# Encoder layer with two attentions and a top-4 mixture of experts

A Trainium2 kernel in Tile, and a series of changes to it. Each change is traced through the code, then its result is given.

The first block, under a manual schedule, computes two attention branches, the gated merge, the first layer norm and the router, with PE writing PSUM and S and V emptying it. The second block walks 32 experts: the sync queue streams weights through 20 slots of `big`, PE forms the gate, up and down products, and `combine` adds the gated rows of every expert but the last into the four PSUM banks `acc[tt][dh]`. The last expert has its own tail, which splits the down product into two column halves and begins the second layer norm while the rest is still being summed. If any expert has more than `CAP` tokens, a conditional block runs the surplus tokens and stores the output again through `final`. The framework generates the semaphores from the tiles each instruction reads and writes, and a tile's slot passes on when its last accessor has finished.

## The inputs

The reference program's inputs, by name, type and shape:

~~~text
x: float32 [1, 256, 1024]
w_in: float32 [1, 1024, 5120]
b_in: float32 [1, 5120]
lambda_q1: float32 [1, 64]
lambda_k1: float32 [1, 64]
lambda_q2: float32 [1, 64]
lambda_k2: float32 [1, 64]
subln_g: float32 [1, 128]
w_proj_a: float32 [1, 512, 1024]
w_proj_b: float32 [1, 512, 1024]
w_out: float32 [1, 1024, 1024]
b_out: float32 [1, 1024]
ln1_g: float32 [1, 1024]
ln1_b: float32 [1, 1024]
w_router: float32 [1, 1024, 32]
b_router: float32 [1, 32]
w_up: float32 [1, 32, 1024, 2048]
b_up: float32 [1, 32, 2048]
w_down: float32 [1, 32, 1024, 1024]
b_down: float32 [1, 32, 1024]
ln2_g: float32 [1, 1024]
ln2_b: float32 [1, 1024]
~~~

## The kernel

This version passes the check below. Parts that the changes do not touch are left out, as marked.

~~~python
import math
from contextlib import ExitStack
import numpy as np
import concourse.bass as bass
import concourse.tile as tile
from concourse import mybir
from concourse._compat import with_exitstack
F32 = mybir.dt.float32
F32R = mybir.dt.float32r
BF16 = mybir.dt.bfloat16
I32 = mybir.dt.int32
AF = mybir.ActivationFunctionType
ALU = mybir.AluOpType
PSUM = bass.MemoryType.PSUM
DRAM = bass.MemoryType.DRAM
P = 128
D = 1024
T = 256
NT = T // P
KD = D // P
NE = 32
TOPK = 4
CAP = 64
HD = 64
FE = 1024
ALPHA = 2.0 ** 0.25
LAM0 = 0.8 - 0.6 * math.exp(0.0)
EPS = 1e-5
LIMIT = 7.0
SWA = 1.702
BIG = 3.0e38
SLOPES = (2.0 ** (-8.0 * np.arange(1, 13) / 12.0)).astype(np.float32)
IDX_A = (0, 1, 3, 4, 6, 7, 9, 10)
IDX_B = (2, 5, 8, 11)
C_ID, C_TRI, C_IO, C_DIST, C_NLC = 0, 128, 256, 384, 896
C_SEL = 1408
C_ALL = 1440
def constants():
    c = np.zeros((P, C_ALL), np.float32)
    p = np.arange(P)
    c[:, C_ID:C_ID + P] = np.eye(P)
    c[:, C_TRI:C_TRI + P] = (p[:, None] < p[None, :])
    c[:, C_IO:C_IO + P] = (p % CAP + 1)[None, :]
    c[:, C_SEL:] = (p[:, None] % NE == np.arange(NE)[None, :])
    t = np.arange(T)
    d = np.abs(t[:, None] - t[None, :])
    n = (d <= 64).astype(int) + (d % 4 == 0) + (d % 16 == 0)
    nlc = np.where(n > 0, -np.log(np.maximum(n, 1)), 1e30)
    for tt in range(NT):
        c[:, C_DIST + tt * T:C_DIST + (tt + 1) * T] = d[tt * P:(tt + 1) * P]
        c[:, C_NLC + tt * T:C_NLC + (tt + 1) * T] = nlc[tt * P:(tt + 1) * P]
    return c
def bcast(ap, n, inner):
    return bass.AP(tensor=ap.tensor, offset=ap.offset, ap=[[0, n], [1, inner]])
@with_exitstack
def encoder(ctx, tc, x, xt, w_mix, b_in, lam, b_out, ln1b, ln2g, ln2b, cols, b_r, w_ex, w_last, b_up, b_dn,
            cst, out):
    nc = tc.nc
    V, S, G, PE = nc.vector, nc.scalar, nc.gpsimd, nc.tensor
    big = ctx.enter_context(tc.tile_pool(name="big", bufs=1))
    const = ctx.enter_context(tc.tile_pool(name="const", bufs=1))
    small = ctx.enter_context(tc.tile_pool(name="small", bufs=2))
    moe = ctx.enter_context(tc.tile_pool(name="moe", bufs=1))
    SLOTS = ("a0", "qa", "qb", "tab", "v", "pt", "p", "gbc", "oa", "ob", "ga", "bup", "gb", "s0", "s1", "s2", "w0", "w1",
             "x0", "x1")
    def slot(n, dt=F32):
        return big.tile([P, 2048], dt, name=f"r_{n}", tag=f"r_{n}")
    def part(t, lo, n, a):
        return t[:, lo:lo + n].rearrange("p (a b) -> p a b", a=a)
    ident = const.tile([P, P], F32, name="ident")
    io1 = const.tile([P, P], F32, name="io1")
    ones = const.tile([P, P], F32, name="ones")
    V.memset(ones, 1.0)
    epsc = const.tile([P, 1], F32, name="epsc")
    V.memset(epsc, EPS)
    sel = const.tile([P, NE], BF16, name="sel")
    bupp = const.tile([P, 2 * FE], BF16, name="bupp")
    x1 = const.tile([P, NT, D], F32, name="x1")
    posm = const.tile([P, NT, NE], F32, name="posm")
    gat = const.tile([P, NT, NE], F32, name="gat")
    gatT = const.tile([NE + 1, NT, P], F32, name="gatT")
    cnti = const.tile([P, NE + 1], I32, name="cnti")
    here = {}
    stream = [("g", 0), ("u", 0)]
    for e in range(NE):
        stream += [(("g", e + 1), ("d", e), ("u", e + 1)), (("d", e),)][e == NE - 1]
    stream = [(b, e, m) for b, e in stream for m in range(4)]
    def load():
        n = len(here)
        b, e, m = stream[n]
        r = slot(SLOTS[n % len(SLOTS)])
        here[b, e, m] = part(r, 0, 2048, 2)
        c = 1024 if n == len(stream) - 1 else 2048
        src = w_last[m] if (b, e) == ("d", NE - 1) else w_ex[e, 4 * "gud".index(b) + m]
        for i in range(0, 2048, c):
            nc.sync.dma_start(r[:, i:i + c], src[:, i:i + c])
    def weights(b, e):
        while (b, e, 3) not in here:
            load()
        return lambda k: here[b, e, k // 2][:, k % 2]
    with ExitStack() as c1:
        c1.enter_context(tc.manual_schedule())
        psm = c1.enter_context(tc.tile_pool(name="psm", bufs=4, space=PSUM))
        pss = c1.enter_context(tc.tile_pool(name="pss", bufs=1, space=PSUM))
        pst = c1.enter_context(tc.tile_pool(name="pst", bufs=2, space=PSUM))
        xraw = x1.rearrange("p a (c t) -> p (a c) t", t=T)
        xtv = xt.rearrange("(k p) t -> p k t", p=P)
        sl = [slot(n) for n in ("s0", "s1", "s2")]
        slabs = {}
        def load_slab(n, c=2048):
            slabs[n] = sl[n % 3]
            for i in range(0, 2048, c):
                nc.sync.dma_start(slabs[n][:, i:i + c], w_mix[n, :, i:i + c])
        slabs[0] = sl[0]
        for k in range(0, 4, 2):
            nc.sync.dma_start(xraw[:, k:k + 2], xtv[:, k:k + 2])
            nc.sync.dma_start(slabs[0][:, k * 512:(k + 2) * 512], w_mix[0, :, k * 512:(k + 2) * 512])
        nc.sync.dma_start(xraw[:, 4:], xtv[:, 4:])
        bcol = const.tile([P, 73], F32, name="bcol")
        S.dma_start(bcol, cols[:, 0:73])
        load_slab(1)
        v = part(slot("v"), 0, 2048, NT)
        tb = slot("tab")
        dist, nlc, vbc = (part(tb, a, b, NT) for a, b in ((0, 512), (512, 512), (1024, 1024)))
# ... lines 125 to 128 left out
        nbq = const.tile([P, 41], F32, name="nbq")
        V.tensor_scalar(nbq, bcol[:, :41], -0.125, None, op0=ALU.mult)
        g08 = const.tile([P, 1], F32, name="g08")
# ... lines 132 to 149 left out
        def at(n, f, *a):
            hooks.setdefault(n, []).append((f, a))
        def next_piece(n):
            for f, a in hooks.pop(n - 1, ()):
                f(*a)
            if n + 3 < 28 * 4:
                split(n + 3)
            return pieces_in.pop(n)
        def products_f(os, n):
            for i in range(4):
                w = next_piece(n + i)
                for j in range(2):
                    for a in range(2):
# ... lines 163 to 167 left out
                        else:
                            PE.matmul(os[j], h, x2, start=i == 0 and a == 0, stop=False)
                            PE.matmul(os[j][:, :T], l, x2[:, :T], start=False, stop=False)
        def products_t(os, n, data, ks, last):
            for i, k in enumerate(ks):
                w = next_piece(n + i)
                for tt in range(NT):
                    h, l = data(k, tt)
                    PE.matmul(os[tt], h, w[:, :512], start=k == 0, stop=False)
                    PE.matmul(os[tt], h, w[:, 512:], start=False, stop=False)
                    PE.matmul(os[tt], l, w[:, :512], start=False, stop=k == last)
        def products_q(o, w, i, tt):
            for a in range(2):
                k = 2 * i + a
                (h, l), wh, wl = merged(k, tt), w[:, a * 256:(a + 1) * 256], w[:, 512 + a * 256:512 + (a + 1) * 256]
                PE.matmul(o, h, wh, start=k == 0, stop=False)
                PE.matmul(o, h, wl, start=False, stop=False)
                PE.matmul(o, l, wh, start=False, stop=k == KD - 1)
        def banks():
            return [psm.tile([P, 512], F32, name="pt", tag="mm") for _ in range(2)]
# ... lines 188 to 190 left out
        def x_of(k, tt):
            return xhl[k][:, tt * P:(tt + 1) * P], xhl[k][:, T + tt * P:T + (tt + 1) * P]
# ... lines 193 to 218 left out
        def turn(name, ts):
            count[name] = count.get(name, -1) + 1
            return ts[count[name] % len(ts)]
        oT = [part(slot(n, F32R), 0, 2048, 8) for n in ("oa", "ob")]
        ob = moe.tile([P, 4, T], F32, name="ob", tag="y")
        def table(head, masked):
            t = turn("tab", tabs_)
            if masked:
                S.activation(t, dist, AF.Copy, scale=float(SLOPES[head]))
                G.tensor_add(t, t, nlc)
            else:
                S.activation(t, dist, AF.Copy, scale=float(SLOPES[head]))
            return t
        def softmaxes(b, c, tabs):
            sc = pss.tile([P, 2, NT, T], F32, name="sc")
# ... lines 234 to 237 left out
            nm = small.tile([P, 4], F32, name="nm")
            z = small.tile([P, 4], F32, name="z")
            ps = []
            for j in range(2):
                p = turn("p", ps_)
                for tt in range(NT):
                    i = 2 * j + tt
                    s = moe.tile([P, T], F32, name="s", tag=("gc", "sg", "at", "y2")[i])
# ... lines 246 to 249 left out
            rz = small.tile([P, 4], F32, name="rz")
# ... lines 251 to 253 left out
        def transposed(p, e):
            tp = pst.tile([P, NT, T], F32, name="pt", tag="tp")
            for st in range(NT):
                for tt in range(NT):
                    PE.transpose(tp[:, st, tt * P:(tt + 1) * P], p[:, tt, st * P:(st + 1) * P], ident)
            t = turn("pT", pTs)
            (S.copy if e is S else V.tensor_copy)(t, tp)
            return t
        def scaled_a(hp):
            ps, rz = held[0, hp]
            for j in range(2):
                V.tensor_scalar(ps[j][:, 0], ps[j][:, 0], rz[:, 2 * j:2 * j + 1], None, op0=ALU.mult)
                S.activation(ps[j][:, 1], ps[j][:, 1], AF.Copy, scale=rz[:, 2 * j + 1:2 * j + 2])
        def turned_a(hp):
            held[0, hp] = [transposed(p, e) for p, e in zip(held[0, hp][0], (S, V))]
        def values_a(hp):
            pts = held.pop((0, hp))
            pv = psm.tile([P, 512], F32, name="pv", tag="mm")[:, :T]
            for st in range(NT):
                for j in range(2):
                    c = (2 * hp + j) * HD
                    PE.matmul(pv[j * HD:(j + 1) * HD], v[:, st, c:c + HD], pts[j][:, st], start=st == 0,
                              stop=st == NT - 1)
            S.copy(oT[0][:, hp], pv)
            V.tensor_sub(oT[0][:, 4 + hp], pv, oT[0][:, hp].bitcast(F32))
        def scaled_b(h):
            (p1, p2), rz = held[1, h]
            nl2 = small.tile([P, 2], F32, name="nl2")
            V.tensor_scalar(nl2, rz[:, 2:4], nlam, None, op0=ALU.mult)
            for tt in range(NT):
                S.activation(p2[:, tt], p2[:, tt], AF.Copy, scale=nl2[:, tt:tt + 1])
                V.scalar_tensor_tensor(p1[:, tt], p1[:, tt], rz[:, tt:tt + 1], p2[:, tt], op0=ALU.mult, op1=ALU.add)
        def turned_b(h):
            held[1, h] = transposed(held[1, h][0][0], S)
        def values_b(h):
            dT = held.pop((1, h))
            pv = psm.tile([P, 512], F32, name="pv", tag="mm")[:, :T]
            c = 512 + h * P
            for st in range(NT):
                PE.matmul(pv, v[:, st, c:c + P], dT[:, st], start=st == 0, stop=st == NT - 1)
            S.copy(ob[:, h], pv)
        def squares_b():
            sq = part(rp, 0, 1024, 4)
            ms = pst.tile([P, 512], F32, name="pt", tag="tp")
            for h in range(4):
                S.activation(sq[:, h], ob[:, h], AF.Square)
                for tt in range(NT):
                    i = 2 * h + tt
                    PE.matmul(ms[:, i:i + 1], sq[:, h, tt * P:(tt + 1) * P], ones[:, 0:1], start=True, stop=True)
            S.activation(rq, ms[:, 0:8], AF.Sqrt, bias=epsc, scale=1.0 / P)
            V.reciprocal(rq, rq)
        def subln_b():
            rb = pss.tile([P, 8, P], F32, name="sc")
            for i in range(8):
                PE.matmul(rb[:, i], rq[:, i:i + 1].to_broadcast([P, P]), ident, start=True, stop=True)
            for h in range(4):
                V.scalar_tensor_tensor(ob[:, h], ob[:, h], g08, rb[:, 2 * h:2 * h + 2].rearrange("p a b -> p (a b)"),
                                       op0=ALU.mult, op1=ALU.mult)
            S.copy(oT[1][:, 0:4], ob)
            V.tensor_sub(oT[1][:, 4:8], ob, oT[1][:, 0:4].bitcast(F32))
        rq = small.tile([P, 8], F32, name="rq")
        lamt = moe.tile([P, 4, HD], F32, name="lamt", tag="oh", bufs=2)
        wr = moe.tile([P, KD, NE], F32, name="wr", tag="ot", bufs=2)
        trif = moe.tile([P, P], F32, name="trif", tag="ot", bufs=2)
        brr = small.tile([1, NE], F32, name="brr")
        def small_loads():
            nc.sync.dma_start(tb[:, 0:1024], cst[:, C_DIST:C_DIST + 1024])
            nc.sync.dma_start(ident, cst[:, C_ID:C_ID + P])
            nc.sync.dma_start(vbc[:, 1], bcast(b_in[2560:3072], P, 512))
            nc.sync.dma_start(lamt.rearrange("p a b -> p (a b)"), bcast(lam, P, 4 * HD))
        def more_loads():
            nc.sync.dma_start(wr.rearrange("p a b -> p (a b)"), cols[:, 73:73 + KD * NE])
            nc.sync.dma_start(brr, b_r[None, :])
            nc.sync.dma_start(trif, cst[:, C_TRI:C_TRI + P])
            nc.sync.dma_start(io1, cst[:, C_IO:C_IO + P])
            nc.sync.dma_start(sums, cst[:, C_SEL:])
        def x_loads():
            for tt in range(NT):
                nc.sync.dma_start(xs[:, tt], x[tt * P:(tt + 1) * P])
            nc.sync.dma_start(bo, bcast(b_out, P, D))
        def gate_rows():
            nc.sync.dma_start(gbc, bcast(b_in[3072:5120], P, 2048))
        def lambdas():
            lp = moe.tile([P, 2, HD], F32, name="lp", tag="og")
            V.tensor_mul(lp, lamt[:, 0:2], lamt[:, 2:4])
            ls = small.tile([P, 2], F32, name="ls")
            V.tensor_reduce(ls, lp, axis=mybir.AxisListType.X, op=ALU.add)
            le = small.tile([P, 2], F32, name="le")
            S.activation(le, ls, AF.Exp)
            V.tensor_sub(nlam, le[:, 1:2], le[:, 0:1])
            V.tensor_scalar(nlam, nlam, -LAM0, None, op0=ALU.add)
        bup = slot("bup")
        bias_ops = []
        def bias_loads():
            G.memset(sel[NE:2 * NE], 0.0)
            for i in range(4):
                q = slice(i * NE, (i + 1) * NE)
                nc.sync.dma_start(bup[q], b_up)
                if i != 1:
                    G.tensor_copy(sel[q], ident[q, q])
            for m in range(8):
                c = slice(m * 256, (m + 1) * 256)
                bias_ops.append(lambda c=c: G.tensor_copy(bupp[:, c], bup[:, c]))
                for h in (slice(2 * NE, P), slice(3 * NE, P)):
                    bias_ops.append(lambda c=c, h=h: G.tensor_sub(bup[h, c], bup[h, c], bupp[h, c]))
                    bias_ops.append(lambda c=c, h=h: G.tensor_copy(bupp[h, c], bup[h, c]))
        def bias_op():
            if bias_ops:
                bias_ops.pop(0)()
        xs = x1
        bo = moe.tile([P, D], F32, name="bo", tag="xe0")
        def residual_in(tt):
            V.scalar_tensor_tensor(xs[:, tt], xs[:, tt], ALPHA, bo, op0=ALU.mult, op1=ALU.add)
        def gate_sigmoids():
            S.activation(gates[0], gates[0], AF.Sigmoid)
            S.activation(gates[1][:, :, 0:512], gates[1][:, :, 0:512], AF.Sigmoid)
        wrg = const.tile([P, KD, NE], F32, name="wrg")
        sums = const.tile([P, NE], F32, name="sums")
        lgb = const.tile([1, NE], F32, name="lgb")
        csm = const.tile([P, NE], F32, name="csm")
        lgbb = const.tile([P, NE], F32, name="lgbb")
        ones16 = const.tile([P, P], BF16, name="ones16")
        tri16 = const.tile([P, P], BF16, name="tri16")
        def router_parts(i):
# ... lines 378 to 381 left out
            elif i == 1:
                pl = pst.tile([P, 512], F32, name="pt", tag="tp")
# ... lines 384 to 391 left out
            else:
                pl = pst.tile([P, 512], F32, name="pt", tag="tp")
                PE.matmul(pl[:, 64:64 + NE], ones[0:1], lgb, start=True, stop=True)
                V.tensor_copy(lgbb, pl[:, 64:64 + NE])
        nlam = const.tile([P, 1], F32, name="nlam")
        def x_parts(k):
            q, xr = slice(k % 4, k % 4 + 2), xraw[:, k:k + 2]
            S.copy(xs2[k // 4][:, q, :T], xr)
            V.tensor_sub(xs2[k // 4][:, q, T:], xr, xs2[k // 4][:, q, :T].bitcast(F32))
        dummy = small.tile([P, 1], F32, name="dummy")
        tables = {}
        def tables_a(hp):
            tables[0, hp] = [table(IDX_A[2 * hp + j], True) for j in range(2)]
        def table_b(h):
            tables[1, h] = [table(IDX_B[h], False)] * 2
        def scores(b, c):
            softmaxes(b, c, tables.pop((b, c)))
# ... lines 409 to 442 left out
        def merged(k, tt):
            return mh[:, k, tt * P:(tt + 1) * P], ml[:, k, tt * P:(tt + 1) * P]
# ... lines 445 to 454 left out
        def merged_turned(h, tts):
            for tt in tts:
                tp = pst.tile([P, 4, P], F32, name="pt", tag="tp")
                for k in range(4):
                    PE.transpose(tp[:, k], gates[1][:, tt, (4 * h + k) * P:(4 * h + k + 1) * P], ident)
                o = slice(4 * h, 4 * h + 4), slice(tt * P, (tt + 1) * P)
                S.copy(mh[:, o[0], o[1]], tp)
                V.tensor_sub(ml[:, o[0], o[1]], tp, mh[:, o[0], o[1]].bitcast(F32))
# ... lines 463 to 469 left out
        st = const.tile([P, NT, 4, 6], F32, name="st")
        lgq = pss.tile([P, NT, 512], F32, name="lgq", tag="sc")
        lgp = lgq[:, :, P:P + NE]
        lq = const.tile([P, NT, P], F32, name="lq")
        def turned_x(u, tt, xT):
            tp = pst.tile([P, 2, P], F32, name="pt", tag="tp")
            for j in range(2):
                PE.transpose(tp[:, j], xs[:, tt, (2 * u + j) * P:(2 * u + j + 1) * P], ident)
            S.copy(xT[:, tt], tp)
        def logits(u, tt, xT):
            for j in range(2):
                k = 2 * u + j
                g = slice(k % 4 * NE, (k % 4 + 1) * NE)
                if u < 3:
                    PE.matmul(lgq[g, tt, :P], wrg[:, k], xT[:, tt, j], start=k < 4, stop=k >= 2)
                else:
                    PE.matmul(lgp[:, tt], xT[:, tt, j], wrg[:, k], start=False, stop=j == 1)
        def summed(u, tt, py):
            xq = xs[:, tt, u * 256:(u + 1) * 256]
            V.tensor_add(xq, py[tt], xq)
            V.bn_stats(st[:, tt, u], xq)
        mv = small.tile([P, NT, 2], F32, name="mv")
        rs = small.tile([P, NT], F32, name="rs")
        ri = small.tile([P, NT], F32, name="ri")
        nmr = small.tile([P, NT], F32, name="nmr")
        lg = const.tile([P, NT, NE], F32, name="lg")
        top = const.tile([P, NT, 8], F32, name="top")
        nv1 = small.tile([P, NT], F32, name="nv1")
        rep = const.tile([P, NT, NE], F32, name="rep")
        ex = const.tile([P, NT, NE], F32, name="ex")
        s16 = const.tile([P, NT, NE], BF16, name="s16")
        zs = small.tile([P, NT], F32, name="zs")
        V.memset(top, BIG)
        def stats(tt):
            V.bn_aggr(mv[:, tt], st[:, tt].rearrange("p a b -> p (a b)"))
            S.activation(rs[:, tt:tt + 1], mv[:, tt, 1:2], AF.Sqrt, bias=epsc, scale=1.0)
            V.reciprocal(ri[:, tt:tt + 1], rs[:, tt:tt + 1])
        def normed(tt):
            t = slice(tt, tt + 1)
            V.scalar_tensor_tensor(nmr[:, t], mv[:, tt, 0:1], -1.0, ri[:, t], op0=ALU.mult, op1=ALU.mult)
            for q in range(2):
                c = slice(q * 512, (q + 1) * 512)
                S.activation(x1[:, tt, c], xs[:, tt, c], AF.Identity, bias=nmr[:, t], scale=ri[:, t])
        def largest(tt):
            V.scalar_tensor_tensor(lg[:, tt], lgp[:, tt], ri[:, tt:tt + 1], lgbb, op0=ALU.mult, op1=ALU.add)
            t8 = small.tile([P, 8], F32, name="t8")
            V.max(t8, lg[:, tt])
            V.tensor_copy(top[:, tt, :TOPK], t8[:, :TOPK])
            V.match_replace(rep[:, tt], top[:, tt], lg[:, tt], -BIG)
            V.tensor_scalar(s16[:, tt], rep[:, tt], -1e38, None, op0=ALU.is_lt)
        xTs = [moe.tile([P, NT, 2, P], F32, name="xT", tag=t) for t in ("gc", "sg", "at", "y2")]
        def both(f, u):
            for tt in range(NT):
                f(u, tt, xTs[u])
        def logit_sums():
            for tt in range(NT):
                PE.matmul(lgp[:, tt], lq[:, tt], sums, start=True, stop=False)
# ... lines 527 to 544 left out
        def quarter(tt, i):
            products_q(py[tt], pieces[i], i, tt)
# ... lines 547 to 571 left out
        rk = pst.tile([P, 512], F32, name="pt", tag="tp")
# ... lines 573 to 581 left out
    def onehot(pos):
        oh = moe.tile([P, NT, 2, CAP], F32, name="oh", tag="oh", bufs=2)
        sh = [P, NT, 2, CAP]
        V.tensor_tensor(oh, io1[:, :].rearrange("p (a b) -> p a b", a=2)[:, None].to_broadcast(sh),
                        pos[:, :, :, None].to_broadcast(sh), op=ALU.is_equal)
        return oh
    def gather_half(ps, oh, xe, h, tag="m"):
        px = ps.tile([P, 4, P], F32, name="px", tag=tag)
        for k in range(4):
            for tt in range(NT):
                PE.matmul(px[:, k], x1[:, tt, (4 * h + k) * P:(4 * h + k + 1) * P],
                          oh[:, tt].rearrange("p a b -> p (a b)"), start=tt == 0, stop=tt == NT - 1)
        for k in range(4):
            f = 41 + 4 * h + k
            S.activation(xe[:, 4 * h + k], px[:, k], AF.Identity, bias=bcol[:, f + 8:f + 9], scale=bcol[:, f:f + 1])
    def gates_of(ps, oh, i, g):
        sh = [P, NT, 2, CAP]
        og = moe.tile([P, NT, 2, CAP], F32, name="og", tag="og")
        V.tensor_mul(og, oh[:, :, i:i + 1].to_broadcast(sh), g[:, :, None, None].to_broadcast(sh))
        po = ps.tile([P, NT, P], F32, name="po", tag="m")
        for tt in range(NT):
            PE.transpose(po[:, tt], og[:, tt].rearrange("p a b -> p (a b)"), ident)
        ot = moe.tile([P, NT, P], F32, name="ot", tag="ot", bufs=2)
        V.tensor_copy(ot, po)
        return ot
    def up(ps, tag, xe, i, w, bias, o, hooks=()):
        pu = ps.tile([P, 512], F32, name="p" + tag)
# ... lines 609 to 618 left out
    def gate(pg):
        gc = moe.tile([P, 512], F32, name="gc", tag="gc")
        V.tensor_scalar(gc, pg, LIMIT, None, op0=ALU.min)
        sg = moe.tile([P, 512], F32, name="sg", tag="sg")
        S.activation(sg, gc, AF.Sigmoid, scale=SWA)
        V.tensor_mul(sg, sg, gc)
        return sg
    def glu(pu, sg):
        uc = moe.tile([P, 512], F32, name="uc", tag="gc")
        V.tensor_scalar(uc, pu, LIMIT, -LIMIT, op0=ALU.min, op1=ALU.max)
        V.scalar_tensor_tensor(uc, uc, 1.0, sg, op0=ALU.add, op1=ALU.mult)
        return uc
    def turned(ps, a):
        pa = ps.tile([P, 4, P], F32, name="pa", tag="m")
        for j in range(4):
            PE.transpose(pa[:, j], a[:, j * P:(j + 1) * P], ident)
        at = moe.tile([P, 4, P], F32, name="at", tag="at")
        S.copy(at, pa)
        return at
    def down(ps, at, w):
        pd = ps.tile([P, 512], F32, name="pd")
        for k in range(KD):
            for dh in range(2):
                PE.matmul(pd[dh * CAP:(dh + 1) * CAP], at[:, k % 4, k // 4 * CAP:(k // 4 + 1) * CAP],
                          w(k)[:, dh * 512:(dh + 1) * 512], start=k == 0, stop=k == KD - 1)
        y = moe.tile([P, 512], F32, name="y2", tag="y2")
        S.copy(y, pd)
        return y
    def routed(o, tt, dh, ot, y, start, stop):
        q = slice(dh * CAP, (dh + 1) * CAP)
        PE.matmul(o, ot[q, tt], y[q], start=start, stop=stop)
    with ExitStack() as c2:
        acc_ps = c2.enter_context(tc.tile_pool(name="acc_ps", bufs=1, space=PSUM, reuse_waits="tile"))
        ps = c2.enter_context(tc.tile_pool(name="ps", bufs=1, space=PSUM, reuse_waits="tile"))
        acc = [[acc_ps.tile([P, 512], F32, name=f"acc{tt}{dh}") for dh in range(2)] for tt in range(NT)]
        ordered = ExitStack()
        ordered.enter_context(tc.manual_schedule())
        def softmax4():
            for tt in range(NT):
                S.activation(ex[:, tt], lg[:, tt], AF.Exp, bias=nv1[:, tt:tt + 1], scale=1.0)
            V.tensor_mul(ex, ex, s16)
            V.tensor_reduce(zs, ex, axis=mybir.AxisListType.X, op=ALU.add)
            S.activation(dummy, zs[:, 0:1], AF.Sigmoid)
            V.reciprocal(zs, zs)
            V.tensor_mul(gat, ex, zs[:, :, None].to_broadcast([P, NT, NE]))
        def counts():
            ct = ps.tile([P, NE], F32, name="ct", tag="m")
            for tt in range(NT):
                PE.matmul(ct, ones16, s16[:, tt], start=tt == 0, stop=tt == NT - 1)
            cnt = const.tile([P, NE + 1], F32, name="cnt")
            V.tensor_copy(cnt[:, :NE], ct)
            V.tensor_reduce(cnt[:, NE:], cnt[:, :NE], axis=mybir.AxisListType.X, op=ALU.max)
            V.tensor_copy(cnti, cnt)
        bdn = moe.tile([NE + 1, D], F32, name="bdn", tag="y")
        V.memset(gatT[NE:NE + 1], ALPHA)
        def down_biases():
            gt = ps.tile([P, T], F32, name="gt", tag="m")
            for tt in range(NT):
                PE.transpose(gt[:NE, tt * P:(tt + 1) * P], gat[:, tt], ident)
            V.tensor_copy(gatT[:NE], gt[:NE].rearrange("e (a b) -> e a b", a=NT))
            for tt in range(NT):
                for dh in range(2):
                    PE.matmul(acc[tt][dh], gatT[:, tt], bdn[:, dh * 512:(dh + 1) * 512], start=False, stop=False)
        def spread(c, m):
            pr = ps.tile([P, 512], F32, name="pr", tag="m")
            for k in range(4):
                PE.matmul(pr[:, k * P:(k + 1) * P], bcol[:, c + k:c + k + 1].to_broadcast([P, P]), m, start=True, stop=True)
            return pr
        def residual(dh):
            ai = moe.tile([P, P], F32, name="ai", tag="og")
            V.tensor_scalar(ai, ident, ALPHA, None, op0=ALU.mult)
            pr = spread(41 + 4 * dh, ai)
            xg = moe.tile([P, NT, 512], F32, name="xg", tag="y")
            for tt in range(NT):
                V.tensor_mul(xg[:, tt], x1[:, tt, dh * 512:(dh + 1) * 512], pr)
                PE.matmul(acc[tt][dh], ident, xg[:, tt], start=False, stop=False)
        def bias_of(e):
            def bias(o, c):
                PE.matmul(o, sel[:, e:e + 1].to_broadcast([P, CAP]), bupp[:, c:c + 512], start=True, stop=False)
            return bias
        xes, ohs, ots, ys, acts = {}, {}, {}, {}, {}
        def prepare(q):
            ohs[q] = onehot(posm[:, :, 2 * q:2 * q + 2])
            xes[q] = moe.tile([P, KD, P], F32, name="xe", tag=f"xe{q % 2}")
        def gate_of(e, hooks=()):
            acts[e] = gate(up(ps, "g", xes[e // 2], e % 2, weights("g", e), bias_of(e), 0, hooks))
        def up_of(e, hooks=()):
            acts[e] = glu(up(ps, "u", xes[e // 2], e % 2, weights("u", e), bias_of(e), FE, hooks), acts[e])
        def turn_of(e):
            acts[e] = turned(ps, acts[e])
        def down_of(e):
            ys[e] = down(ps, acts.pop(e), weights("d", e))
        def gates_for(e):
            ots[e] = gates_of(ps, ohs[e // 2], e % 2, gat[:, :, e])
        def combine(e):
            ot, y = ots.pop(e), ys.pop(e)
            for tt in range(NT):
                for dh in range(2):
                    routed(acc[tt][dh], tt, dh, ot, y, e == 0, e == NE - 1)
        prepare(0)
        for h in range(2):
            gather_half(ps, ohs[0], xes[0], h, ("m", "pd")[h])
        softmax4()
        S.dma_start(bdn[:NE], b_dn)
        S.dma_start(bdn[NE:], ln1b[None, :])
        gate_of(0, {3: counts})
        up_of(0, {3: lambda: gates_for(0)})
        for e in range(NE):
            n = e + 1
            nq = n // 2 + 1
            more = n % 2 and nq < NE // 2
            def first(n=n, nq=nq):
                prepare(nq)
                gather_half(ps, ohs[nq], xes[nq], 0)
            if n < NE:
                hooks = {5: lambda e=e: turn_of(e)}
                if more:
                    hooks[1] = first
                if n == NE - 1:
                    rows2, fo = part(slot(SLOTS[4]), 0, 2048, 2), part(slot(SLOTS[5]), 0, 2048, 2)
                    gb2 = moe.tile([2, 512], F32, name="gb2", tag="y")
                    for j, r in enumerate((ln2g, ln2b)):
                        S.dma_start(gb2[j:j + 1], r[None, 0:512])
                    def rows(j, dh):
                        S.copy(rows2[:, j, dh * 512:(dh + 1) * 512], spread(57 + 8 * j + 4 * dh, ident))
                    for k, a in zip((1, 2, 3, 4), ((0, 0), (0, 1), (1, 0), (1, 1))):
                        hooks[k] = lambda a=a: rows(*a)
                gate_of(n, hooks)
            else:
                S.activation(dummy, ots[e][:, 0, 0:1], AF.Sqrt, bias=epsc, scale=0.0)
                turn_of(e)
            if e < NE - 1:
                down_of(e)
            if n < NE:
                hooks = {2: lambda e=e: combine(e), 6: lambda n=n: gates_for(n)}
                if more:
                    hooks[4] = lambda nq=nq: gather_half(ps, ohs[nq], xes[nq], 1)
# ... lines 756 to 759 left out
                residual((e - 17) // 2)
            if e == 3:
                most = nc.values_load(cnti[0:1, NE:NE + 1], min_val=0, max_val=T)
        at, ot = acts.pop(NE - 1), ots.pop(NE - 1)
        weights("d", NE - 1)
        pds = [ps.tile([P, 512], F32, name="pd2", tag=t) for t in ("pd", "pg")]
        sts = [small.tile([P, 2, 6], F32, name=f"st2{tt}") for tt in range(NT)]
        hg = moe.tile([P, NT, 512], F32, name="hg", tag="xe0")
        def last_products(m, ks):
            for k in ks:
                w = part(here["d", NE - 1, 2 * m + k // 4].rearrange("p a b -> p (a b)"), 0, 2048, 4)
                PE.matmul(pds[m][k % 2 * CAP:(k % 2 + 1) * CAP], at[:, k % 4, k // 4 * CAP:(k // 4 + 1) * CAP],
                          w[:, k % 4], start=k < 2, stop=k >= KD - 2)
        def last_sums(m):
            y = moe.tile([P, 512], F32, name="yl", tag=("y2", "gc")[m])
            S.copy(y[:, :256], pds[m][:, :256])
            V.tensor_copy(y[:, 256:], pds[m][:, 256:])
            for tt in range(NT):
                PE.matmul(acc[tt][m], ot[:, tt], y, start=False, stop=True)
        def stats(m, tt):
            V.bn_stats(sts[tt][:, m], acc[tt][m])
        last_products(0, range(KD))
        last_products(1, range(2))
        last_sums(0)
        for tt in range(NT):
            stats(0, tt)
        for tt in range(NT):
            V.tensor_mul(hg[:, tt], acc[tt][0], rows2[:, 0, :512])
        last_products(1, range(2, KD))
        last_sums(1)
        ms2 = small.tile([P, NT, 2], F32, name="ms2")
        rr = small.tile([P, NT], F32, name="rr2")
        rs = small.tile([P, NT], F32, name="rs2")
        mr = small.tile([P, NT, 2], F32, name="mr2")
        V.memset(mr, 1.0)
        mrT = moe.tile([2, NT, P], F32, name="mrT", tag="oh", bufs=2)
        dg = moe.tile([P, NT, P], F32, name="dg", tag="og")
        def scales(tt):
            t = slice(tt, tt + 1)
            stats(1, tt)
            V.bn_aggr(ms2[:, tt], sts[tt].rearrange("p a b -> p (a b)"))
            S.activation(rr[:, t], ms2[:, tt, 1:2], AF.Sqrt, bias=epsc, scale=1.0)
        def shifts(tt):
            t = slice(tt, tt + 1)
            V.reciprocal(rs[:, t], rr[:, t])
            V.scalar_tensor_tensor(mr[:, tt, 0:1], ms2[:, tt, 0:1], -1.0, rs[:, t], op0=ALU.mult, op1=ALU.mult)
            S.activation(dg[:, tt], ident, AF.Copy, scale=rs[:, t])
            tp = ps.tile([2, P], F32, name="tp2", tag="m")
            PE.transpose(tp, mr[:, tt], ident)
            pb = ps.tile([P, 512], F32, name="pb", tag=("pu", "pd")[tt])
            PE.matmul(pb, dg[:, tt], hg[:, tt], start=True, stop=False)
            S.copy(mrT[:, tt], tp)
            PE.matmul(pb, mrT[:, tt], gb2, start=False, stop=True)
            return pb
        def second(tt):
            o, h = fo[:, tt, 512:], acc[tt][1]
            V.scalar_tensor_tensor(o, h, ms2[:, tt, 0:1], rows2[:, 0, 512:], op0=ALU.subtract, op1=ALU.mult)
            V.scalar_tensor_tensor(o, o, rs[:, tt:tt + 1], rows2[:, 1, 512:], op0=ALU.mult, op1=ALU.add)
            nc.sync.dma_start(out[tt * P:(tt + 1) * P, 512:], o)
        scales(0)
        scales(1)
        pbs = [shifts(0), shifts(1)]
        for tt in range(NT):
            S.copy(fo[:, tt, :512], pbs[tt])
            S.dma_start(out[tt * P:(tt + 1) * P, :512], fo[:, tt, :512])
            second(tt)
        ordered.close()
        def final(h):
            sts = [small.tile([P, 2, 6], F32, name=f"st2{tt}") for tt in range(NT)]
            ms = small.tile([P, NT, 2], F32, name="ms2")
            rr = small.tile([P, NT], F32, name="rr2")
            rs = small.tile([P, NT], F32, name="rs2")
            for tt in range(NT):
                for i in range(2):
                    V.bn_stats(sts[tt][:, i], h[tt][i])
                V.bn_aggr(ms[:, tt], sts[tt].rearrange("p a b -> p (a b)"))
                S.activation(rr[:, tt:tt + 1], ms[:, tt, 1:2], AF.Sqrt, bias=epsc, scale=1.0)
                V.reciprocal(rs[:, tt:tt + 1], rr[:, tt:tt + 1])
                for i in range(2):
                    c = slice(i * 512, (i + 1) * 512)
                    o, r = fo[:, tt, c], rs[:, tt:tt + 1]
                    V.scalar_tensor_tensor(o, h[tt][i], ms[:, tt, 0:1], rows2[:, 0, c], op0=ALU.subtract, op1=ALU.mult)
                    V.scalar_tensor_tensor(o, o, r, rows2[:, 1, c], op0=ALU.mult, op1=ALU.add)
                    nc.sync.dma_start(out[tt * P:(tt + 1) * P, c], o)
        with tc.If(most > CAP), ExitStack() as c3:
            dr = c3.enter_context(tc.tile_pool(name="dr", bufs=1, space=DRAM))
            hs = part(slot(SLOTS[0]), 0, 2048, NT)
            for tt in range(NT):
                for i in range(2):
                    V.tensor_copy(hs[:, tt, i * 512:(i + 1) * 512], acc[tt][i])
            pg = part(slot(SLOTS[1]), 0, 2 * NE * NT, NE)
            for tt in range(NT):
                V.tensor_copy(pg[:, :, tt], posm[:, tt])
                V.tensor_copy(pg[:, :, NT + tt], gat[:, tt])
            pgd = dr.tile([P, NE, 2 * NT], F32, name="pgd")
            nc.sync.dma_start(pgd, pg)
            with tc.For_i(0, NE, 1) as e:
                n = nc.values_load(cnti[0:1, bass.ds(e, 1)], min_val=0, max_val=T)
                with tc.If(n > CAP):
                    ws = {}
                    names = iter(SLOTS[2:4] + SLOTS[6:])
                    for m in range(12):
                        r = slot(next(names))
                        ws["gud"[m // 4], m % 4] = part(r, 0, 2048, 2)
                        nc.sync.dma_start(r, w_ex[bass.ds(e, 1), m].rearrange("a p n -> p (a n)"))
                    r2 = slot(next(names))
                    rc = slot(next(names))
                    bt = r2[0:1]
                    nc.sync.dma_start(bt, b_up[bass.ds(e, 1)])
                    pc = rc[:, 0:2 * NT]
                    nc.sync.dma_start(pc, pgd[:, bass.ds(e, 1)].rearrange("p a c -> p (a c)"))
                    def bias(o, c):
                        PE.matmul(o, ones[0:1, :CAP], bt[:, c:c + 512], start=True, stop=False)
                    for m, b0 in enumerate((CAP, 3 * CAP)):
                        with tc.If(n > b0):
                            pos = small.tile([P, NT, 2], F32, name="pos")
                            for i in range(2):
                                V.tensor_scalar(pos[:, :, i], pc[:, :NT], float(-b0 - i * CAP), None, op0=ALU.add)
                            oh = onehot(pos)
                            xe = moe.tile([P, KD, P], F32, name="xe", tag="xe0")
                            for h in range(2):
                                gather_half(ps, oh, xe, h)
                            for i in range(2):
                                w = lambda b: lambda k: ws[b, k // 2][:, k % 2]
                                ot = gates_of(ps, oh, i, pc[:, NT:])
                                sg = gate(up(ps, "g", xe, i, w("g"), bias, 0))
                                a = glu(up(ps, "u", xe, i, w("u"), bias, FE), sg)
                                y = down(ps, turned(ps, a), w("d"))
                                for tt in range(NT):
                                    for dh in range(2):
                                        pc2 = ps.tile([P, 512], F32, name="pc2", tag="m")
                                        routed(pc2, tt, dh, ot, y, True, True)
                                        hv = hs[:, tt, dh * 512:(dh + 1) * 512]
                                        V.tensor_add(hv, hv, pc2)
            final([[hs[:, tt, i * 512:(i + 1) * 512] for i in range(2)] for tt in range(NT)])
_INS = ["x", "xt", "w_mix", "b_in", "lam", "b_out", "ln1_b", "ln2_g", "ln2_b",
        "cols", "b_router", "w_ex", "w_last", "b_up", "b_down", "cst"]
def kernel(**inputs):
    import concourse.bacc as bacc
    from concourse.bass_utils import run_bass_kernel_spmd
    a = {k: np.asarray(v)[0] for k, v in inputs.items()}
    a["xt"] = np.ascontiguousarray(a["x"].T)
    a["lam"] = np.concatenate([a["lambda_q1"], a["lambda_q2"], a["lambda_k1"], a["lambda_k2"]])
    rows = np.concatenate([a[k] for k in ("b_in", "subln_g", "ln1_g", "ln1_b", "ln2_g", "ln2_b")]).reshape(-1, P)
    wr = a["w_router"].reshape(KD, P, NE).transpose(1, 0, 2).reshape(P, KD * NE)
    a["cols"] = np.concatenate([rows.T, wr], axis=1)
    a["cst"] = constants()
    def tiles(w, r0, rows, columns):
        w = w[r0:r0 + rows * P].reshape(rows, P, -1, columns).transpose(2, 1, 0, 3)
        return w.reshape(-1, P, 2048)
    def wide(w):
        h = [tiles(w, r, 4, 512) for r in range(0, len(w), 512)]
        return np.stack(h, axis=1).reshape(-1, P, 2048)
    wi = a["w_in"]
    a["w_mix"] = np.concatenate(
        [wide(wi[:, 1024:1536]), tiles(wi[:, :1024], 0, KD, 256), wide(wi[:, 2560:3072]), tiles(wi[:, 1536:2560], 0, KD, 256)]
        + [wide(wi[:, 3072:])]
        + [wide(a[w][:, h * 512:(h + 1) * 512]) for h in range(2) for w in ("w_proj_a", "w_proj_b")]
        + [wide(a["w_out"][:, :512]), tiles(a["w_out"][:, 512:], 0, KD, 256)])
    up = a["w_up"].reshape(NE, 4, 2, P, 2, FE).transpose(0, 4, 1, 3, 2, 5).reshape(NE, 8, P, 2048)
    dn = a["w_down"].reshape(NE, 4, 2, P, D).transpose(0, 1, 3, 2, 4).reshape(NE, 4, P, 2048)
    a["w_ex"] = np.concatenate([up, dn], axis=1)
    a["w_last"] = wide(a["w_down"][NE - 1])
    nc = bacc.Bacc("TRN2", target_bir_lowering=False, num_devices=1)
    arrays, args = {}, []
    for name in _INS:
        v = np.ascontiguousarray(a[name])
        arrays["in_" + name] = v
        args.append(nc.dram_tensor("in_" + name, v.shape, mybir.dt.from_np(v.dtype), kind="ExternalInput").ap())
    o = nc.dram_tensor("out_0", (T, D), F32, kind="ExternalOutput").ap()
    with tile.TileContext(nc) as tc:
        encoder(tc, *args, o)
    r = run_bass_kernel_spmd(nc, [arrays], core_ids=[0])
    return r.results[0]["out_0"].reshape(1, T, D)
~~~

## The check

Each version is built for the chip and then run in the instruction-level simulator with its race detector on. The run must end, and the outputs must be finite and agree with the reference within bounds. A version can fail by a data race (a PSUM bank conflict among them), a semaphore race, a deadlock, NaN or inf, wrong values, a read of memory that it has not written, or a refusal by the build. The simulator fills memory that was never written with NaN and refuses most reads of bytes that still belong to an earlier tile. Tile gives a tile its slot at its first write; tiles of one tag take their slots in the order in which the code first writes them, while other ready work may be reordered; a deadlock over slots is found when the kernel is built.

## Change 1, to the kernel above

~~~diff
--- before.py
+++ after.py
@@ -762,27 +762,27 @@
                 most = nc.values_load(cnti[0:1, NE:NE + 1], min_val=0, max_val=T)
         at, ot = acts.pop(NE - 1), ots.pop(NE - 1)
         weights("d", NE - 1)
-        pds = [ps.tile([P, 512], F32, name="pd2", tag=t) for t in ("pd", "pg")]
+        pds = [ps.tile([P, 256], F32, name="pd2", tag=t) for t in ("pd", "pg")]
         sts = [small.tile([P, 2, 6], F32, name=f"st2{tt}") for tt in range(NT)]
         hg = moe.tile([P, NT, 512], F32, name="hg", tag="xe0")
-        def last_products(m, ks):
+        def last_products(dh, ks):
             for k in ks:
-                w = part(here["d", NE - 1, 2 * m + k // 4].rearrange("p a b -> p (a b)"), 0, 2048, 4)
-                PE.matmul(pds[m][k % 2 * CAP:(k % 2 + 1) * CAP], at[:, k % 4, k // 4 * CAP:(k // 4 + 1) * CAP],
-                          w[:, k % 4], start=k < 2, stop=k >= KD - 2)
-        def last_sums(m):
-            y = moe.tile([P, 512], F32, name="yl", tag=("y2", "gc")[m])
-            S.copy(y[:, :256], pds[m][:, :256])
-            V.tensor_copy(y[:, 256:], pds[m][:, 256:])
-            for tt in range(NT):
-                PE.matmul(acc[tt][m], ot[:, tt], y, start=False, stop=True)
-        def stats(m, tt):
-            V.bn_stats(sts[tt][:, m], acc[tt][m])
+                w = part(here["d", NE - 1, 2 * dh + k // 4].rearrange("p a b -> p (a b)"), 0, 2048, 4)
+                for h in range(2):
+                    PE.matmul(pds[dh][h * CAP:(h + 1) * CAP], at[:, k % 4, k // 4 * CAP:(k // 4 + 1) * CAP],
+                              w[:, k % 4, h * 256:(h + 1) * 256], start=k == 0, stop=k == KD - 1)
+        def last_sums(dh):
+            y = moe.tile([P, 256], F32, name="yl", tag=("y2", "gc")[dh])
+            S.copy(y, pds[dh])
+            for tt in range(NT):
+                for h in range(2):
+                    q = slice(h * CAP, (h + 1) * CAP)
+                    PE.matmul(acc[tt][dh][:, h * 256:(h + 1) * 256], ot[q, tt], y[q], start=False, stop=h == 1)
         last_products(0, range(KD))
         last_products(1, range(2))
         last_sums(0)
         for tt in range(NT):
-            stats(0, tt)
+            V.bn_stats(sts[tt][:, 0], acc[tt][0])
         for tt in range(NT):
             V.tensor_mul(hg[:, tt], acc[tt][0], rows2[:, 0, :512])
         last_products(1, range(2, KD))
@@ -796,7 +796,7 @@
         dg = moe.tile([P, NT, P], F32, name="dg", tag="og")
         def scales(tt):
             t = slice(tt, tt + 1)
-            stats(1, tt)
+            V.bn_stats(sts[tt][:, 1], acc[tt][1])
             V.bn_aggr(ms2[:, tt], sts[tt].rearrange("p a b -> p (a b)"))
             S.activation(rr[:, t], ms2[:, tt, 1:2], AF.Sqrt, bias=epsc, scale=1.0)
         def shifts(tt):
@@ -825,7 +825,6 @@
             second(tt)
         ordered.close()
         def final(h):
-            sts = [small.tile([P, 2, 6], F32, name=f"st2{tt}") for tt in range(NT)]
             ms = small.tile([P, NT, 2], F32, name="ms2")
             rr = small.tile([P, NT], F32, name="rr2")
             rs = small.tile([P, NT], F32, name="rs2")
~~~

The last expert's down products now put column halves rather than alternate k on the two partition halves of pds, last_sums adds each half to its own 256 columns of acc, and final() reuses the outer sts. Two things are to be checked: whether both column halves of acc[tt][dh] are complete and readable when V.bn_stats reads them, and whether the outer sts still owns its slots when final() rewrites it.

After `last_products(dh, ...)`, rows 0-63 of `pds[dh]` hold the first 256 columns of half dh and rows 64-127 hold the next 256, and `S.copy(y, pds[dh])` carries both to `y`. For one tt, `last_sums` then issues two matmuls back to back: `ot[0:64, tt]` with `y[0:64]`, and `ot[64:128, tt]` with `y[64:128]`. Each contracts 64 rows, so they are two row tiles of the array. Both write all 128 partitions of one bank, `acc[tt][dh]`, at columns 0-255 and 256-511.

No line stands between them, and PE runs different row tiles concurrently. The Trainium skill's page "PSUM — Partial Sum Buffer" says such writes to one bank and quadrant collide, and software must order them. In `combine`, by contrast, each row half dh goes to its own bank. The first pair is `last_sums(0)` at tt = 0, on `acc[0][0]`.

The outer `sts` are the only tiles of tags `st20` and `st21`, each with two slots, so that place holds. The two writes of `acc[0][0]` race before `V.bn_stats` reads them.

Verdict: it fails with a data race.

Result: the version failed with a data race.

~~~text
PsumBankConflict: PSUM bank conflict (core 0): PE WRITE(acc00_1931) and the earlier PE WRITE(acc00_1931) both use PSUM bank 0, partitions 0-31, and nothing orders them: the earlier instruction is PE instruction #3377 and engine PE is only synchronized with PE instructions through #3372. PSUM collision: two Tensor Engine matmuls from different row tiles (stationary operands at SBUF partitions 0 and 64, tiling mode 64x128) write the same PSUM bank quadrant (partitions 0-127 and 0-127) without ordering. The PE array runs different row tiles of one tiling mode concurrently; on trn2 this is NRT error 1004 (PSUM_COLLISION) at 4 or more fp32 columns per matmul and silently wrong sums at 1-2 columns. Order the two with a semaphore wait, or put them on different banks. (neuron-cc's scheduler fences such pairs, in a pass concourse does not run; Tile serializes the accesses to each PSUM bank.)
[cut]
~~~

## Change 2, to the kernel above

~~~diff
--- before.py
+++ after.py
@@ -650,7 +650,10 @@
     with ExitStack() as c2:
         acc_ps = c2.enter_context(tc.tile_pool(name="acc_ps", bufs=1, space=PSUM, reuse_waits="tile"))
         ps = c2.enter_context(tc.tile_pool(name="ps", bufs=1, space=PSUM, reuse_waits="tile"))
-        acc = [[acc_ps.tile([P, 512], F32, name=f"acc{tt}{dh}") for dh in range(2)] for tt in range(NT)]
+        accs = [acc_ps.tile([P, D], F32, name=f"acc{tt}") for tt in range(NT)]
+        acc = [[accs[tt][:, dh * 512:(dh + 1) * 512] for dh in range(2)] for tt in range(NT)]
+        def cols_of(t, m):
+            return t.rearrange("p (h c) -> p h c", h=2)[:, :, m * 256:(m + 1) * 256]
         ordered = ExitStack()
         ordered.enter_context(tc.manual_schedule())
         def softmax4():
~~~

The four one-bank accumulators become two tiles accs of D columns, with acc[tt][dh] now a 512-column slice, and a helper cols_of is defined. Two things are to be checked: whether each slice acc[tt][dh] fills exactly one PSUM bank so that a start flag clears no other slice, and whether both banks of each accs tile are released by the earlier pools before its first write.

Each tile of `accs` has 1024 fp32 columns, 4096 bytes per partition, which is two banks of 2048 bytes. The slice `accs[tt][:, dh * 512:(dh + 1) * 512]` starts at byte 0 or 2048 and is 2048 bytes long, so it covers one bank exactly. The Trainium skill's page "PSUM — Partial Sum Buffer" limits what a start flag clears to the bank that holds the output's start. `combine(0)` passes `e == 0` as start for four slices in four banks, and each clears only itself. `combine` still sends row halves 0 and 1 to different banks.

The two tiles take four banks, as the four did. The tags "m", "pg", "pu" and "pd" of `ps` take the other four, eight in all. The pools `psm`, `pss` and `pst` close with c1, and every accessor of their tiles is written ahead of c2. A tile's first write now waits for two banks instead of one. Those releases depend only on instructions of c1, none of which needs `accs`. The wait therefore ends, and `cols_of` is never called.

Verdict: it passes the check.

Result: the version passed the check.

## Change 3, to the kernel above

~~~diff
--- before.py
+++ after.py
@@ -779,13 +779,12 @@
         def stats(m, tt):
             V.bn_stats(sts[tt][:, m], acc[tt][m])
         last_products(0, range(KD))
-        last_products(1, range(2))
         last_sums(0)
         for tt in range(NT):
             stats(0, tt)
         for tt in range(NT):
             V.tensor_mul(hg[:, tt], acc[tt][0], rows2[:, 0, :512])
-        last_products(1, range(2, KD))
+        last_products(1, range(KD))
         last_sums(1)
         ms2 = small.tile([P, NT, 2], F32, name="ms2")
         rr = small.tile([P, NT], F32, name="rr2")
@@ -795,15 +794,14 @@
         mrT = moe.tile([2, NT, P], F32, name="mrT", tag="oh", bufs=2)
         dg = moe.tile([P, NT, P], F32, name="dg", tag="og")
         def scales(tt):
-            t = slice(tt, tt + 1)
-            stats(1, tt)
             V.bn_aggr(ms2[:, tt], sts[tt].rearrange("p a b -> p (a b)"))
-            S.activation(rr[:, t], ms2[:, tt, 1:2], AF.Sqrt, bias=epsc, scale=1.0)
+            S.activation(rr[:, tt:tt + 1], ms2[:, tt, 1:2], AF.Sqrt, bias=epsc, scale=1.0)
         def shifts(tt):
             t = slice(tt, tt + 1)
             V.reciprocal(rs[:, t], rr[:, t])
             V.scalar_tensor_tensor(mr[:, tt, 0:1], ms2[:, tt, 0:1], -1.0, rs[:, t], op0=ALU.mult, op1=ALU.mult)
             S.activation(dg[:, tt], ident, AF.Copy, scale=rs[:, t])
+        def first(tt):
             tp = ps.tile([2, P], F32, name="tp2", tag="m")
             PE.transpose(tp, mr[:, tt], ident)
             pb = ps.tile([P, 512], F32, name="pb", tag=("pu", "pd")[tt])
@@ -811,18 +809,26 @@
             S.copy(mrT[:, tt], tp)
             PE.matmul(pb, mrT[:, tt], gb2, start=False, stop=True)
             return pb
+        def first_out(tt, pb):
+            S.copy(fo[:, tt, :512], pb)
+            S.dma_start(out[tt * P:(tt + 1) * P, :512], fo[:, tt, :512])
         def second(tt):
             o, h = fo[:, tt, 512:], acc[tt][1]
             V.scalar_tensor_tensor(o, h, ms2[:, tt, 0:1], rows2[:, 0, 512:], op0=ALU.subtract, op1=ALU.mult)
+            if tt == 0:
+                shifts(1)
             V.scalar_tensor_tensor(o, o, rs[:, tt:tt + 1], rows2[:, 1, 512:], op0=ALU.mult, op1=ALU.add)
             nc.sync.dma_start(out[tt * P:(tt + 1) * P, 512:], o)
+        stats(1, 0)
         scales(0)
+        stats(1, 1)
+        shifts(0)
         scales(1)
-        pbs = [shifts(0), shifts(1)]
-        for tt in range(NT):
-            S.copy(fo[:, tt, :512], pbs[tt])
-            S.dma_start(out[tt * P:(tt + 1) * P, :512], fo[:, tt, :512])
-            second(tt)
+        pb = first(0)
+        second(0)
+        first_out(0, pb)
+        first_out(1, first(1))
+        second(1)
         ordered.close()
         def final(h):
             sts = [small.tile([P, 2, 6], F32, name=f"st2{tt}") for tt in range(NT)]
~~~

The tail runs all of last_products(1) after the first half's sums and splits shifts into shifts and first, with shifts(1) issued inside second(0). Two things are to be checked: whether rs, mr and dg for tt=1 are written by shifts(1) before first(1) and second(1) read them, and whether the new order lets every engine and the slots "m", "pu" and "pd" proceed without a circular wait.

`scales(1)` is issued ahead of `first(0)`, so `rr[:, 1:2]` has its writer before `second(0)` reaches `shifts(1)`. There `shifts(1)` writes `rs[:, 1:2]`, `mr[:, 1, 0:1]` and `dg[:, 1]`; the ones in `mr` come from `V.memset`. `first(1)` and `second(1)` are issued after `second(0)` returns, so all three have their writers ahead of their readers.

S runs in the order root 0, `dg` 0, root 1, `mrT` 0, `dg` 1, `fo` 0, `mrT` 1, `fo` 1. On V, the reciprocal of `shifts(1)` waits for root 1, which needs the second `V.bn_aggr` and stands behind `dg` 0 on S; what both need is earlier on V. S's `dg` 1 waits for that reciprocal. PE's work in `first(0)` needs `mr` 0, `dg` 0 and `mrT` 0, all ahead of `dg` 1.

Slot "m" passes to the second `tp` once S has copied the first. Slot "pu" is free after expert 31's `glu`. Slot "pd" is free after `last_sums(0)` has copied `pds[0]`. Every wait points to an earlier instruction, so no circle closes.

Verdict: it passes the check.

Result: the version passed the check.

## Change 4, on top of change 2

~~~diff
--- before.py
+++ after.py
@@ -741,7 +741,7 @@
                     rows2, fo = part(slot(SLOTS[4]), 0, 2048, 2), part(slot(SLOTS[5]), 0, 2048, 2)
                     gb2 = moe.tile([2, 512], F32, name="gb2", tag="y")
                     for j, r in enumerate((ln2g, ln2b)):
-                        S.dma_start(gb2[j:j + 1], r[None, 0:512])
+                        S.dma_start(part(gb2[j:j + 1], 0, 512, 2), cols_of(r[None, :], 0))
                     def rows(j, dh):
                         S.copy(rows2[:, j, dh * 512:(dh + 1) * 512], spread(57 + 8 * j + 4 * dh, ident))
                     for k, a in zip((1, 2, 3, 4), ((0, 0), (0, 1), (1, 0), (1, 1))):
@@ -765,29 +765,31 @@
                 most = nc.values_load(cnti[0:1, NE:NE + 1], min_val=0, max_val=T)
         at, ot = acts.pop(NE - 1), ots.pop(NE - 1)
         weights("d", NE - 1)
-        pds = [ps.tile([P, 512], F32, name="pd2", tag=t) for t in ("pd", "pg")]
-        sts = [small.tile([P, 2, 6], F32, name=f"st2{tt}") for tt in range(NT)]
+        pds = [ps.tile([P, 256], F32, name="pd2", tag=t) for t in ("pd", "pg")]
+        sts = moe.tile([P, NT, 4, 6], F32, name="st2", tag="sg")
         hg = moe.tile([P, NT, 512], F32, name="hg", tag="xe0")
         def last_products(m, ks):
             for k in ks:
                 w = part(here["d", NE - 1, 2 * m + k // 4].rearrange("p a b -> p (a b)"), 0, 2048, 4)
-                PE.matmul(pds[m][k % 2 * CAP:(k % 2 + 1) * CAP], at[:, k % 4, k // 4 * CAP:(k // 4 + 1) * CAP],
-                          w[:, k % 4], start=k < 2, stop=k >= KD - 2)
+                for h in range(2):
+                    PE.matmul(pds[m][h * CAP:(h + 1) * CAP], at[:, k % 4, k // 4 * CAP:(k // 4 + 1) * CAP],
+                              w[:, k % 4, h * 256:(h + 1) * 256], start=k == 0, stop=k == KD - 1)
         def last_sums(m):
-            y = moe.tile([P, 512], F32, name="yl", tag=("y2", "gc")[m])
-            S.copy(y[:, :256], pds[m][:, :256])
-            V.tensor_copy(y[:, 256:], pds[m][:, 256:])
-            for tt in range(NT):
-                PE.matmul(acc[tt][m], ot[:, tt], y, start=False, stop=True)
+            y = moe.tile([P, 256], F32, name="yl", tag=("y2", "gc")[m])
+            S.copy(y, pds[m])
+            for tt in range(NT):
+                for dh in range(2):
+                    routed(acc[tt][dh][:, m * 256:(m + 1) * 256], tt, dh, ot, y, False, m == 1)
         def stats(m, tt):
-            V.bn_stats(sts[tt][:, m], acc[tt][m])
+            for dh in range(2):
+                V.bn_stats(sts[:, tt, 2 * m + dh], acc[tt][dh][:, m * 256:(m + 1) * 256])
         last_products(0, range(KD))
         last_products(1, range(2))
         last_sums(0)
         for tt in range(NT):
             stats(0, tt)
         for tt in range(NT):
-            V.tensor_mul(hg[:, tt], acc[tt][0], rows2[:, 0, :512])
+            V.tensor_mul(part(hg[:, tt], 0, 512, 2), cols_of(accs[tt], 0), cols_of(rows2[:, 0], 0))
         last_products(1, range(2, KD))
         last_sums(1)
         ms2 = small.tile([P, NT, 2], F32, name="ms2")
@@ -800,7 +802,7 @@
         def scales(tt):
             t = slice(tt, tt + 1)
             stats(1, tt)
-            V.bn_aggr(ms2[:, tt], sts[tt].rearrange("p a b -> p (a b)"))
+            V.bn_aggr(ms2[:, tt], sts[:, tt].rearrange("p a b -> p (a b)"))
             S.activation(rr[:, t], ms2[:, tt, 1:2], AF.Sqrt, bias=epsc, scale=1.0)
         def shifts(tt):
             t = slice(tt, tt + 1)
@@ -815,27 +817,26 @@
             PE.matmul(pb, mrT[:, tt], gb2, start=False, stop=True)
             return pb
         def second(tt):
-            o, h = fo[:, tt, 512:], acc[tt][1]
-            V.scalar_tensor_tensor(o, h, ms2[:, tt, 0:1], rows2[:, 0, 512:], op0=ALU.subtract, op1=ALU.mult)
-            V.scalar_tensor_tensor(o, o, rs[:, tt:tt + 1], rows2[:, 1, 512:], op0=ALU.mult, op1=ALU.add)
-            nc.sync.dma_start(out[tt * P:(tt + 1) * P, 512:], o)
+            o, h = cols_of(fo[:, tt], 1), cols_of(accs[tt], 1)
+            V.scalar_tensor_tensor(o, h, ms2[:, tt, 0:1], cols_of(rows2[:, 0], 1), op0=ALU.subtract, op1=ALU.mult)
+            V.scalar_tensor_tensor(o, o, rs[:, tt:tt + 1], cols_of(rows2[:, 1], 1), op0=ALU.mult, op1=ALU.add)
+            nc.sync.dma_start(cols_of(out[tt * P:(tt + 1) * P], 1), o)
         scales(0)
         scales(1)
         pbs = [shifts(0), shifts(1)]
         for tt in range(NT):
-            S.copy(fo[:, tt, :512], pbs[tt])
-            S.dma_start(out[tt * P:(tt + 1) * P, :512], fo[:, tt, :512])
+            S.copy(cols_of(fo[:, tt], 0), part(pbs[tt], 0, 512, 2))
+            S.dma_start(cols_of(out[tt * P:(tt + 1) * P], 0), cols_of(fo[:, tt], 0))
             second(tt)
         ordered.close()
         def final(h):
-            sts = [small.tile([P, 2, 6], F32, name=f"st2{tt}") for tt in range(NT)]
             ms = small.tile([P, NT, 2], F32, name="ms2")
             rr = small.tile([P, NT], F32, name="rr2")
             rs = small.tile([P, NT], F32, name="rs2")
             for tt in range(NT):
                 for i in range(2):
-                    V.bn_stats(sts[tt][:, i], h[tt][i])
-                V.bn_aggr(ms[:, tt], sts[tt].rearrange("p a b -> p (a b)"))
+                    V.bn_stats(sts[:, tt, i], h[tt][i])
+                V.bn_aggr(ms[:, tt], sts[:, tt, 0:2].rearrange("p a b -> p (a b)"))
                 S.activation(rr[:, tt:tt + 1], ms[:, tt, 1:2], AF.Sqrt, bias=epsc, scale=1.0)
                 V.reciprocal(rs[:, tt:tt + 1], rr[:, tt:tt + 1])
                 for i in range(2):
@@ -922,7 +923,7 @@
     up = a["w_up"].reshape(NE, 4, 2, P, 2, FE).transpose(0, 4, 1, 3, 2, 5).reshape(NE, 8, P, 2048)
     dn = a["w_down"].reshape(NE, 4, 2, P, D).transpose(0, 1, 3, 2, 4).reshape(NE, 4, P, 2048)
     a["w_ex"] = np.concatenate([up, dn], axis=1)
-    a["w_last"] = wide(a["w_down"][NE - 1])
+    a["w_last"] = wide(a["w_down"][NE - 1].reshape(D, 2, 2, 256).transpose(0, 2, 1, 3).reshape(D, D))
     nc = bacc.Bacc("TRN2", target_bir_lowering=False, num_devices=1)
     arrays, args = {}, []
     for name in _INS:
~~~

The tail now splits the output into interleaved 256-column blocks through cols_of and a permuted w_last, and keeps statistics in one moe tile sts of tag "sg", which final() also uses. Two things are to be checked: whether w_last's column order matches the blocks of accs, rows2, gb2 and out, and whether sts and gate()'s sg in the overflow branch can share the slot "sg" given final()'s later use.

The host view `reshape(D, 2, 2, 256).transpose(0, 2, 1, 3)` turns column dh*512 + m*256 + c into position m*512 + dh*256 + c. `wide` stores block m at 2*m + k//4, so `w[:, k % 4, h * 256:(h + 1) * 256]` holds the columns with dh = h. `routed` adds them at `acc[tt][dh][:, m * 256:(m + 1) * 256]`. `cols_of` picks those same columns of `accs`, `rows2`, `gb2`'s source, `fo` and `out`, so the orders match.

`moe` has bufs=1, so the tag "sg" has one slot. `sts` takes it at the first `V.bn_stats` of `stats(0, 0)`, and its last reader is the `V.bn_aggr` in `final`. Between them stands the `tc.For_i` of the overflow branch, whose `gate` creates another tile of tag "sg" and writes it with `S.activation(sg, gc, AF.Sigmoid, scale=SWA)`.

The loop cannot be placed until `sts` gives up the one slot. `sts` is released only after `final`. `final` reads `hs`, which the loop's `V.tensor_add(hv, hv, pc2)` writes, so it follows the loop. The circle is closed, and the build finds it whatever `most` would be.

Verdict: it deadlocks.

Result: the version deadlocked.

~~~text
DeadlockException: Deadlock detected!
Tile sg_6100 (needed by I-5984, BassTileLoopBlock from kernel.py::860) is waiting for a slot of tag 'sg' (without tag= or offset=, a tile's tag is its name) of pool 'moe' (bufs=1); all of that tag's slots are held by st2_5873.
If the tiles on a line above must be live at the same time, raise bufs= for their tag or give some of them another tag.
  line 934, in kernel: with tile.TileContext(nc) as tc:
~~~

## Change 5, to the kernel above

~~~diff
--- before.py
+++ after.py
@@ -829,18 +829,37 @@
             ms = small.tile([P, NT, 2], F32, name="ms2")
             rr = small.tile([P, NT], F32, name="rr2")
             rs = small.tile([P, NT], F32, name="rs2")
-            for tt in range(NT):
-                for i in range(2):
-                    V.bn_stats(sts[tt][:, i], h[tt][i])
+            nm = small.tile([P, 1], F32, name="nm2")
+            sts = [small.tile([P, 2, 6], F32, name=f"st2{tt}") for tt in range(NT)]
+            def stats(tt, i):
+                V.bn_stats(sts[tt][:, i], h[tt][i])
+            def root(tt):
                 V.bn_aggr(ms[:, tt], sts[tt].rearrange("p a b -> p (a b)"))
                 S.activation(rr[:, tt:tt + 1], ms[:, tt, 1:2], AF.Sqrt, bias=epsc, scale=1.0)
-                V.reciprocal(rs[:, tt:tt + 1], rr[:, tt:tt + 1])
-                for i in range(2):
-                    c = slice(i * 512, (i + 1) * 512)
-                    o, r = fo[:, tt, c], rs[:, tt:tt + 1]
+            def block(tt, i):
+                c = slice(i * 512, (i + 1) * 512)
+                o, r = fo[:, tt, c], rs[:, tt:tt + 1]
+                if (tt, i) == (0, 1):
+                    S.activation(o, h[tt][i], AF.Identity, bias=nm, scale=r)
+                    G.tensor_mul(o, o, rows2[:, 0, c])
+                    G.tensor_add(o, o, rows2[:, 1, c])
+                else:
                     V.scalar_tensor_tensor(o, h[tt][i], ms[:, tt, 0:1], rows2[:, 0, c], op0=ALU.subtract, op1=ALU.mult)
                     V.scalar_tensor_tensor(o, o, r, rows2[:, 1, c], op0=ALU.mult, op1=ALU.add)
-                    nc.sync.dma_start(out[tt * P:(tt + 1) * P, c], o)
+                ((S if (tt, i) == (0, 1) else nc.sync)).dma_start(out[tt * P:(tt + 1) * P, c], o)
+            stats(0, 0)
+            stats(0, 1)
+            root(0)
+            stats(1, 0)
+            V.reciprocal(rs[:, 0:1], rr[:, 0:1])
+            V.scalar_tensor_tensor(nm, ms[:, 0, 0:1], -1.0, rs[:, 0:1], op0=ALU.mult, op1=ALU.mult)
+            stats(1, 1)
+            root(1)
+            V.reciprocal(rs[:, 1:2], rr[:, 1:2])
+            for b in ((0, 0), (1, 0), (1, 1), (0, 1)):
+                block(*b)
+        final(acc)
+        ordered.close()
         with tc.If(most > CAP), ExitStack() as c3:
             dr = c3.enter_context(tc.tile_pool(name="dr", bufs=1, space=DRAM))
             hs = part(slot(SLOTS[0]), 0, 2048, NT)
~~~

final() is rewritten with an interleaved order and one block on S and G, and is also called on acc after the existing tail, followed by another ordered.close(). Two things are to be checked: whether the repeated writes of fo and out follow the earlier stores from the same places, and whether the further tiles of st20, st21, ms2, rr2 and rs2 take slots whose earlier readers have finished.

`final(acc)` stores block (tt, i) from `fo[:, tt, c]` to `out`, with c 0:512 or 512:1024, the same four blocks that the tail stored. Rewriting a block of `fo` depends on the tail's DMA that reads it. By the Trainium skill's page "DMA: Bandwidth & Descriptors", the full completion increment means the data has landed. So the old bytes are in `out` before `fo` changes, and the new store reads the changed `fo`. Block (0, 1) forms h*rs - mean*rs on S, and G then multiplies and adds `rows2` in SBUF, which is the same formula. Nothing writes `acc` after `last_sums(1)`, and the second `ordered.close()` finds an empty stack.

Each call of `final` creates `sts` twice, but the first list is never written and takes no slot. Written tiles of `st20`, `st21`, `ms2`, `rr2` and `rs2` number three per tag (tail, `final(acc)`, overflow) for two slots. The third waits for the tail's tile, whose readers are all written ahead of `final(acc)` and need nothing later. `nm2` has two tiles for two slots, so every first write gets its slot.

Verdict: it passes the check.

Result: the version passed the check.
